# A change to a kernel

A Trainium2 kernel in Tile for eight cores. Each change is traced through the code before it is run; then its result is given, and at the end why.

## The inputs

From the reference program:

~~~python
D_MODEL = 2048
BATCH = 1
SEQ = 256
DEPTH = 1
N_MEM = 256
CONV_WIDTH = D_MODEL // 2
CONV_K = 3
HG_HEADS = 8
HG_KEY_DIM = 128
HG_VAL_DIM = D_MODEL // 2 // HG_HEADS
HG_FWIDTH = HG_HEADS * HG_KEY_DIM
HG_VWIDTH = HG_HEADS * HG_VAL_DIM
HG_CHUNK = 64
LOG_TINY = 1e-30
MEM_HEADS = 4
MEM_HEAD_DIM = D_MODEL // 2 // MEM_HEADS
MEM_WIDTH = MEM_HEADS * MEM_HEAD_DIM
BRANCH_WIDTH = D_MODEL // 2
N_BRANCH = 3
FFN_DIM = 256 * (-(-8 * D_MODEL // (3 * 256)))
RMS_EPS = 1e-6
IN_SPLITS = [CONV_WIDTH, CONV_WIDTH, CONV_WIDTH,
             HG_FWIDTH, HG_FWIDTH, HG_VWIDTH, HG_VWIDTH,
             MEM_WIDTH,
             D_MODEL, D_MODEL, D_MODEL]
N_IN = sum(IN_SPLITS)
kernel_name = 'hybrid_conv_hgrn2_memxattn_block'
_drawn_inputs = setup_float32
def setup_float32(seed: int = 0) -> dict:
    key = jax.random.key(0)
    ks = jax.random.split(key, 20)
    def nrm(k, shape, scale):
        return jax.random.normal(k, shape, jnp.float32) * scale
    def gain(k):
        return 1.0 + nrm(k, (DEPTH, D_MODEL), 0.02)
    return {
        'x': nrm(ks[0], (BATCH, SEQ, D_MODEL), 1.0),
        'mem': nrm(ks[1], (BATCH, N_MEM, D_MODEL), 1.0),
        'w_in': nrm(ks[2], (DEPTH, D_MODEL, N_IN), D_MODEL ** -0.5),
        'conv_mix_w': nrm(ks[3], (DEPTH, CONV_K, CONV_WIDTH), CONV_K ** -0.5),
        'hg_lower_bounds': nrm(ks[4], (DEPTH, HG_FWIDTH), 0.1),
        'hg_norm_w': 1.0 + nrm(ks[5], (DEPTH, HG_VWIDTH), 0.02),
        'w_mem_kv': nrm(ks[6], (DEPTH, D_MODEL, 2 * MEM_WIDTH), D_MODEL ** -0.5),
        'w_branch': nrm(ks[7], (DEPTH, N_BRANCH, BRANCH_WIDTH, D_MODEL), BRANCH_WIDTH ** -0.5),
        'w_out': nrm(ks[8], (DEPTH, D_MODEL, D_MODEL), D_MODEL ** -0.5),
        'norm_mix_pre': gain(ks[9]),
        'norm_mix_post': gain(ks[10]),
        'norm_mem': gain(ks[11]),
        'norm_ffn_pre': gain(ks[12]),
        'norm_ffn_post': gain(ks[13]),
        'w_ffn_up': nrm(ks[14], (DEPTH, D_MODEL, 2 * FFN_DIM), D_MODEL ** -0.5),
        'conv_ffn_w': nrm(ks[15], (DEPTH, CONV_K, FFN_DIM), CONV_K ** -0.5),
        'conv_ffn_b': nrm(ks[16], (DEPTH, FFN_DIM), 0.01),
        'w_ffn_down': nrm(ks[17], (DEPTH, FFN_DIM, D_MODEL), FFN_DIM ** -0.5),
    }
def setup_float32(seed=0):
    import zlib
    import numpy as np
    out = dict(_drawn_inputs(seed))
    spreads = {}
    factors = {'hg_norm_w': 27.154,
     'norm_mix_post': 3.478,
     'norm_mem': 8.0,
     'norm_ffn_pre': 3.504,
     'norm_ffn_post': 16.631,
     'conv_ffn_b': 24.296}
    for name, (base, spread) in spreads.items():
        noise = np.random.default_rng([zlib.crc32(name.encode()), seed]).standard_normal(out[name].shape)
        drawn = base * np.exp(spread * noise) if base else spread * noise
        out[name] = __import__('jax').numpy.asarray(drawn.astype(out[name].dtype))
    for name, factor in factors.items():
        out[name] = (out[name] * factor).astype(out[name].dtype)
    return out
def setup_inputs():
    return {k: jnp.asarray(v).astype(jnp.bfloat16) for k, v in setup_float32(0).items()}
~~~

## The kernel

This version passes the check below. Parts that the changes do not touch are left out, as marked.

~~~python
import numpy as np
import concourse.bass as bass
from concourse import mybir
from concourse.libnrt import CoreAddress, get_dma_mask_from_physical
F32 = mybir.dt.float32
BF = mybir.dt.bfloat16
U8 = mybir.dt.uint8
ACTF = mybir.ActivationFunctionType
ALU = mybir.AluOpType
AX = mybir.AxisListType
ALL = ("core_a", "core_b", "hbm")
GROUPS = [list(range(8))]
# ... lines 13 to 15 left out
def input_shard_spec():
    return {
        "mem": (None, ALL, None),
# ... lines 19 to 23 left out
        "conv_ffn_w": (None, None, ALL),
        "conv_ffn_b": (None, ALL),
        "w_ffn_down": (None, ALL, None),
    }
def _consts():
    import ml_dtypes
    p = np.arange(128)
    ident = np.eye(128, dtype=np.float32)
    ones = np.full((128, 128), 1.0 / 128, np.float32)
    cb = np.concatenate([ident, ones], 1).astype(ml_dtypes.bfloat16)
    blk = (p[:, None] // 8 == p[None, :] // 8).astype(np.float32) / 2048.0
    blk4 = (p[:, None] // 4 == p[None, :] // 4).astype(np.float32) / 2048.0
    blk = np.concatenate([blk4, blk], 1)
    j, i = p[:, None], p[None, :]
    masks = []
    for w in (64, 32, 16, 8, 4, 2):
        m = (j // (2 * w) == i // (2 * w)) & (j % (2 * w) < w) & (i % (2 * w) >= w)
# ... lines 41 to 48 stand in the diff
    out = outs[0]
    cb_np, blk_np, mk_np = _consts()
    d_cb = nc.inline_tensor(cb_np, name="c_idones")
    d_blk = nc.inline_tensor(blk_np, name="c_blk")
    d_mk = nc.inline_tensor(mk_np, name="c_masks")
    pid = SP.snap(SP.partition_id())
    hd = SP.snap(pid // 2)
    parity = SP.snap(pid % 2)
    w_in = ins["w_in"][0]
    w_mkv = ins["w_mem_kv"][0]
    w_up = ins["w_ffn_up"][0]
    w_br = ins["w_branch"][0]
    w_out = ins["w_out"][0]
    w_dn = ins["w_ffn_down"][0]
# ... lines 63 to 69 stand in the diff
        pp = st.enter_context(tc.psum_pool(name="pp", bufs=8))
        st.enter_context(tc.manual_schedule(engines={mybir.EngineType.PE, mybir.EngineType.Activation, mybir.EngineType.DVE}))
        def ps(shape, dt=F32):
# ... lines 73 to 93 stand in the diff
        GP.memset(stf[:], 0.0)
        GP.memset(fo[:], 1.0)
        GP.memset(sc[:], 0.0)
        GP.memset(u[:, 0:2], 0.0)
        def cvec(val, nm):
            t = cp.tile([128, 1], F32, name=nm)
            V.memset(t[:], val)
            return t
        epst, two50, ln50, mhalf = cvec(EPS, "epst"), cvec(2.0 ** -50, "two50"), cvec(-50.0 * LN2, "ln50"), cvec(-0.5, "mhalf")
        zero = cvec(0.0, "zero")
# ... lines 104 to 111 stand in the diff
                                  reason="few bulk loads in flight")
            bulk.append(i)
        def chunk(name):
            return wp.tile([128, 16, 256], BF, name=name, tag="w")
        def cols(name, src, off):
            t = chunk(name)
            r = src[:, bass.ds(off, 256)].rearrange("(k p) n -> p k n", p=128)
            for h in range(2):
# ... lines 120 to 144 stand in the diff
            t = cp.tile([128, 256], BF, name="r_" + name)
            src = ins[name][0:1, :].rearrange("o (g c) -> o g c", g=8).to_broadcast([16, 8, 256])
            SP.dma_start(out=t[:], in_=src)
            gains[name] = t
        xres = cp.tile([128, 2, 256], BF, name="xres")
        for t in range(2):
            SP.dma_start(out=xres[:, t, :],
                         in_=ins["x"][0, bass.ds(pid * 16 + 128 * t, 16), :].rearrange("t (g c) -> (t g) c", g=8))
        wBr = []
        for b in range(3):
            t = chunk("wBr%d" % b) if b != 1 else wBr[0]
            o = 8 if b == 1 else 0
            load(t[:, o:o + 8, :], w_br[b].rearrange("(k p) n -> p k n", p=128))
            wBr.append(t)
        wO = chunk("wO")
# ... lines 160 to 190 stand in the diff
        kT = cp.tile([128, 2, 256], BF, name="kT")
        qT = cp.tile([128, 2, 256], BF, name="qT")
        yr = [cp.tile([128, 8, 256], BF, name="yr%d" % b) for b in range(3)]
        mixr = [cp.tile([128, 8, 256], BF, name="mixr%d" % t) for t in range(2)]
        h2r = [cp.tile([128, 8, 16, 16], BF, name="h2r%d" % t) for t in range(2)]
        mT = xp.tile([128, 8, 16, 32], BF, name="mT", tag="x8")
        hold = tc.collective(replica_groups=GROUPS, sems=13, shared_outs=[
            t[:] for t in [mT, rF, rI, rQ, rG, rV, rCB, rCC, rCV, kT, qT] + yr + mixr + h2r])
        cc = hold.__enter__()
        def pair_send(slot, sends, arrive):
            sem = cc.sems[slot]
            for arm in tc.SwitchCoreId([mybir.EngineType.Pool], n=128):
                phys = arm.pa.phys
                for dst, src, j in sends(phys % 2):
                    to = CoreAddress.from_physical(phys - phys % 2 + j)
                    cc.remote_dma(dst, src, remote_sem=sem, pid=to.pnc, routing_id=to.rid,
                                  dma_engine_mask=get_dma_mask_from_physical(phys, phys - phys % 2 + j))
            cc.wait_inc(sem, 32, acquire=[t for t in arrive])
        def halves(e, even, odd):
            return lambda par: [((odd if par else even)[:], e[:, j, :], j) for j in range(2)]
        junk = big([128, 2048], BF, "junk")
        def trans(src, dst, gain, h, t, eng):
            pt = ps([128, 8, 128], BF)
            for k in range(8):
                kk = 8 * h + k
                PE.transpose(pt[:, k, :], src[:, t, 128 * kk:128 * (kk + 1)], ident)
            if eng is V:
                V.tensor_tensor(dst[:, 8 * h:8 * h + 8, 128 * t:128 * (t + 1)], pt[:],
                                gain[:, 8 * h:8 * h + 8].unsqueeze(2).to_broadcast([128, 8, 128]), ALU.mult)
            else:
# ... lines 221 to 232 stand in the diff
        trans(xin, hT, gx, 1, 0, V)
        ssm = cp.tile([128, 1], F32, name="ssm")
        rm = cp.tile([128, 1], F32, name="rm")
# ... lines 236 to 241 stand in the diff
        S.activation(rm[:], rm[:], ACTF.Exp, scale=-0.5)
# ... lines 243 to 258 stand in the diff
                            gm.rearrange("p (q k) -> p k q", q=4)[:, k, :].unsqueeze(1).to_broadcast([128, 32, 4]),
                            ALU.mult)
# ... lines 261 to 270 stand in the diff
        V.reciprocal(lb[:, 2:3], lb[:, 1:2])
        V.tensor_tensor(lb[:, 3:4], lb[:, 1:2], lb[:, 2:3], ALU.mult)
        V.tensor_tensor(lb[:, 4:5], lb[:, 3:4], lb[:, 3:4], ALU.subtract)
        V.tensor_scalar(lb[:, 4:5], lb[:, 4:5], 0.0, 1.0, ALU.max, ALU.min)
        V.tensor_scalar(lb[:, 5:6], lb[:, 4:5], TINY, None, ALU.add)
        V.tensor_scalar(lb[:, 6:7], lb[:, 4:5], -1.0, 1.0, ALU.mult, ALU.add)
        V.tensor_tensor(lb[:, 7:8], lb[:, 5:6], lb[:, 6:7], ALU.add)
        def proj2(w, rhs):
            p = ps([128, 2, 256])
            for c in range(2):
                for k in range(16):
                    PE.matmul(p[:, c, :], lhsT=w[:, k, 128 * c:128 * c + 128], rhs=rhs(k), start=(k == 0), stop=(k == 15))
            return p
        def xk(k):
            return hT[:, k, :]
        def scaled(p, dt):
            e = big([128, 2, 256], dt, "e") if dt == F32 else t2.tile([128, 2, 256], dt, name="e")
            V.tensor_tensor(e[:], p[:], Rx[:].unsqueeze(1).to_broadcast([128, 2, 256]), ALU.mult)
            return e
        p1 = proj2(wP1, xk)
        pr = ps([128, 256])
        PE.matmul(pr[:], lhsT=onesf[:], rhs=dg[:].rearrange("p a b -> p (a b)"), start=True, stop=True)
        Rx = cp.tile([128, 256], F32, name="Rx")
        S.copy(Rx[:], pr[:])
        e1 = scaled(p1, F32)
        pair_send(0, halves(e1, rF, rI), [rF[:], rI[:]])
        p2 = proj2(wP2, xk)
        e2 = scaled(p2, BF)
        pair_send(1, halves(e2, rQ, rG), [rQ[:], rG[:]])
        def t1(nm, shape=(128, 256), dt=F32):
            return tp.tile(list(shape), dt, name=nm)
        def silu_a(z):
            zc = t2.tile([128, 256], F32, name="zc", tag="f1", bufs=4)
            V.tensor_scalar(zc[:], z, -40.0, None, ALU.max)
            S.activation(zc[:], zc[:], ACTF.Exp, scale=-1.0)
            S.activation(zc[:], zc[:], ACTF.Ln, bias=1.0)
            S.activation(zc[:], zc[:], ACTF.Exp, scale=-1.0)
            return zc
        ef, Lf, l2, sg, kt, lf, bt = [t1(n) for n in ("ef", "Lf", "l2", "sg", "kt", "lf", "bt")]
        V.tensor_scalar(ef[:], rF[:], -75.0, None, ALU.max)
        S.activation(ef[:], ef[:], ACTF.Exp, scale=-1.0)
        S.activation(Lf[:], ef[:], ACTF.Ln, bias=two50[:], scale=2.0 ** -50)
        S.activation(l2[:], ef[:], ACTF.Ln, bias=lb[:, 7:8], scale=lb[:, 5:6])
        V.scalar_tensor_tensor(lf[:], l2[:], -50.0 * LN2, Lf[:], ALU.add, ALU.subtract)
        for c in range(2):
            s = slice(128 * c, 128 * c + 128)
            V.tensor_tensor_scan(bt[:, s], lf[:, s], zero[:].to_broadcast([128, 128]), 0.0, ALU.add, ALU.add)
        S.activation(sg[:], Lf[:], ACTF.Exp, bias=ln50[:], scale=-1.0)
        odd = lf[:].rearrange("p (n h) -> p n h", h=2)[:, :, 1]
# ... lines 320 to 329 stand in the diff
            xv = X[:, l, :].rearrange("p (n h w) -> p n h w", h=2, w=w)
            ref = bv[:, :, 0, w - 1:w].to_broadcast([128, nb, w])
            V.tensor_tensor(xv[:, :, 0, :], ref, bv[:, :, 0, :], ALU.subtract)
            V.tensor_tensor(xv[:, :, 1, :], bv[:, :, 1, :], ref, ALU.subtract)
        def pair_gram(l, w):
            def vw(t):
                return t.rearrange("p (n h w) -> p n h w", h=2, w=w)
            xv, gv = vw(X[:, l, :]), vw(G[:, l, :])
# ... lines 338 to 344 stand in the diff
            decay(l, LW[l])
        V.tensor_scalar(X[:, 6, 0:128], bt[:, 0:128], -1.0, bt[:, 127:128], ALU.mult, ALU.add)
        V.tensor_copy(X[:, 6, 128:256], bt[:, 128:256])
        S.activation(X[:, 4:7, :], X[:, 4:7, :], ACTF.Exp)
# ... lines 349 to 377 stand in the diff
            p = ps([128, 2, 128], BF)
            for t in range(2):
                PE.transpose(p[:, t, :], src[:, 128 * t:128 * t + 128], ident)
            S.copy(dst[:], p[:])
        tok_major(rIb, vt)
        sct = t1("sct", (128, 128), BF)
        for l0 in range(0, 8, 2):
            pg = ps([128, 2, 2, 128])
            for l in (l0, l0 + 1):
                if l == 7:
                    PE.matmul(pg[:, 1, 0, :], lhsT=G[:, 6, 0:128], rhs=G[:, 6, 128:256], start=True, stop=True)
                    continue
                for c in range(2):
                    s = slice(128 * c, 128 * c + 128)
                    if l < 6:
                        PE.matmul(pg[:, l - l0, c, :], lhsT=G[:, l, s], rhs=G[:, l, s], start=True, stop=True)
                    else:
                        PE.matmul(pg[:, 0, c, :], lhsT=qb[:, 1, s], rhs=qb[:, 0, s], start=True, stop=True)
            for l in (l0, l0 + 1):
# ... lines 397 to 403 stand in the diff
            sl = slice(128 * tok, 128 * tok + 128)
            p = ps([128, 128])
            for k in range(16):
                PE.matmul(p[:], lhsT=wG[b][:, k, 128 * c:128 * c + 128], rhs=hT[:, k, sl], start=(k == 0), stop=(k == 15))
            V.tensor_tensor(zg[:, b, c, :], p[:], Rx[:, sl], ALU.mult)
        zg0 = tp.tile([128, 3, 2, 128], F32, name="zg")
        gate(zg0, 0, 0, 0)
        pscs = []
        for t in range(2):
            psc = ps([128, 256])
            for c in range(2):
                PE.matmul(psc[:], lhsT=qT[:, c, 128 * t:128 * t + 128], rhs=kT[:, c, :], start=(c == 0), stop=(c == 1))
            pscs.append(psc)
        gate(zg0, 0, 1, 0)
        pes = []
        for t in range(2):
            mx = t2.tile([128, 1], F32, name="mx")
            V.reduce_max(mx[:], pscs[t][:], axis=AX.X)
            V.tensor_scalar(mx[:], mx[:], -1.0 / 16, None, ALU.mult)
            pe_ = t2.tile([128, 256], F32, name="pe_", tag="f1", bufs=4)
            sm = t2.tile([128, 1], F32, name="sm")
            S.activation(pe_[:], pscs[t][:], ACTF.Exp, bias=mx[:], scale=1.0 / 16, accum_out=sm[:])
            pes.append((pe_, sm))
        po = ps([128, 256])
        PE.matmul(po[:, 0:128], lhsT=vt[:, 0, :], rhs=sc[:, 0, :], start=True, stop=True)
        PE.matmul(po[:, 128:256], lhsT=vt[:, 0, :], rhs=sct[:], start=True, stop=False)
        PE.matmul(po[:, 128:256], lhsT=vt[:, 1, :], rhs=sc[:, 1, :], start=False, stop=True)
        osq = t1("osq", dt=BF)
        S.activation(osq[:], po[:], ACTF.Square)
# ... lines 433 to 443 stand in the diff
            V.reciprocal(sm[:], sm[:])
            pb = t2.tile([128, 256], BF, name="pb", tag="hb", bufs=3)
            V.tensor_scalar(pb[:], pe_[:], sm[:], None, ALU.mult)
            pbs.append(pb)
        V.tensor_tensor(ro[:], ro[:], sgg[:], ALU.mult)
        yb = t1("yb", dt=BF)
        V.scalar_tensor_tensor(yb[:], po[:], par[:, 36:37], ro[:], ALU.mult, ALU.mult)
        def gather_y(b, src):
# ... lines 452 to 468 stand in the diff
                PE.transpose(ptp[:, m, 128 * t:128 * t + 128], pbs[t][:, 128 * m:128 * m + 128], ident)
        S.copy(pT[:], ptp[:])
        gate(zg0, 2, 0, 0)
        pym = ps([128, 256])
        for m in range(2):
            PE.matmul(pym[:], lhsT=mv[:, m, :], rhs=pT[:, m, :], start=(m == 0), stop=(m == 1))
        ym = t1("ym", dt=BF)
# ... lines 476 to 484 stand in the diff
                sizes=dict(S=8, t=16, g=8, c=256))
            cc.wait_inc(cc.sems[slot], n, acquire=[rr])
        def sum_parts(rr):
            pm = ps([128, 256])
            for r in range(8):
                PE.matmul(pm[:], lhsT=ident, rhs=rr[:, r, :], start=(r == 0), stop=(r == 7))
            return pm
        def rstd_a(v):
            sq = t2.tile([128, 256], BF, name="sqj", tag="hb", bufs=3)
            ss = t2.tile([128, 1], F32, name="ssq")
            S.activation(sq[:], v, ACTF.Square, accum_out=ss[:])
            return ss
        def rstd_b(ss):
            pr = ps([128, 1])
            PE.matmul(pr[:], lhsT=blk[:, 1, :], rhs=ss[:], start=True, stop=True)
            r = t2.tile([128, 1], F32, name="rsd")
# ... lines 501 to 507 stand in the diff
            for b in (1, 0, 2):
                for k in range(8):
                    w = wBr[b][:, (8 if b == 1 else 0) + k, 128 * c:128 * c + 128]
                    PE.matmul(pb_[:, b, :], lhsT=w, rhs=yr[b][:, k, ts], start=(k == 0), stop=(k == 7))
            pr = t2.tile([128, 3, 128], F32, name="mpr")
            V.scalar_tensor_tensor(pr[:], gt[t][:, :, c, :], 1.0, pb_[:], ALU.add, ALU.mult)
            V.tensor_tensor(pr[:, 0, :], pr[:, 0, :], pr[:, 1, :], ALU.add)
            V.tensor_tensor(mg[:, c, :], pr[:, 0, :], pr[:, 2, :], ALU.add)
        def mix_out(mg):
            part = big([128, 2048], BF, "part")
            pos = []
            for n in range(4):
                po_ = ps([128, 512])
                PE.matmul(po_[:], lhsT=mg[:, 0, :], rhs=wOv[:, 0, 512 * n:512 * n + 512], start=True, stop=False)
                pos.append(po_)
            for n in range(4):
                PE.matmul(pos[n][:], lhsT=mg[:, 1, :], rhs=wOv[:, 1, 512 * n:512 * n + 512], start=False, stop=True)
                if n % 2 == 0:
                    S.mul(part[:, 512 * n:512 * n + 512], pos[n][:], 0.5)
                else:
                    V.tensor_scalar(part[:, 512 * n:512 * n + 512], pos[n][:], 0.5, None, ALU.mult)
            return part
        def chain1(t, part):
# ... lines 531 to 536 left out
            m = t2.tile([128, 256], F32, name="rsm", tag="f1", bufs=4)
            V.scalar_tensor_tensor(m[:], pm[:], r[:], gains["norm_mix_post"][:], ALU.mult, ALU.mult)
            V.tensor_tensor(x1[:, t, :], m[:], xres[:, t, :], ALU.add)
            ss2 = rstd_a(x1[:, t, :])
            yield
            r2 = rstd_b(ss2)
            h2 = t2.tile([128, 256], BF, name="h2", tag="hb", bufs=3)
            V.scalar_tensor_tensor(h2[:], x1[:, t, :], r2[:], gains["norm_ffn_pre"][:], ALU.mult, ALU.mult)
            yield
            pt = ps([128, 2, 128], BF)
            for c in range(2):
                PE.transpose(pt[:, c, :], h2[:, 128 * c:128 * c + 128], ident)
            hs = t2.tile([128, 8, 2, 16], BF, name="hs")
            V.tensor_copy(hs[:, :, 0, :], pt[:, 0, :].rearrange("p (t g) -> p g t", g=8))
            S.copy(hs[:, :, 1, :], pt[:, 1, :].rearrange("p (t g) -> p g t", g=8))
            n = cc.remote_dma_broadcast_einops(
                h2r[t][:].rearrange("p r k t -> p r (k t)"), hs[:].rearrange("p g c t -> p (g c t)"),
                remote_sem=cc.sems[10 + t], repeat="R p f -> S p R f")
            cc.wait_inc(cc.sems[10 + t], n, acquire=[h2r[t][:]])
            yield
        mg0 = t2.tile([128, 2, 128], BF, name="mg")
        merge_c(0, 0, mg0)
        merge_c(0, 1, mg0)
        psf = ps([128, 64], BF)
        PE.transpose(psf[:], stf[:], ident[0:64, 0:64])
        fpar = cp.tile([128, 64], F32, name="fpar")
# ... lines 563 to 623 stand in the diff
            send_parts(part, ffnr[:, t, :, :], t)
            yield
            pm = sum_parts(ffnr[:, t, :, :])
            ss = rstd_a(pm[:])
            yield
            r = rstd_b(ss)
            m = t2.tile([128, 256], F32, name="rsm", tag="f1", bufs=4)
            V.scalar_tensor_tensor(m[:], pm[:], r[:], gains["norm_ffn_post"][:], ALU.mult, ALU.mult)
            fo_ = t2.tile([128, 256], BF, name="fin", tag="hb", bufs=3)
            V.tensor_tensor(fo_[:], m[:], x1[:, t, :], ALU.add)
            n = cc.remote_dma_broadcast_einops(fr[:, t, :, :], fo_[:], remote_sem=cc.sems[2 + t], repeat="R p f -> S p R f")
            cc.wait_inc(cc.sems[2 + t], n, acquire=[fr[:, t, :, :]])
            SP.dma_start(out=out[0, 128 * t:128 * t + 128, :].rearrange("(R t) (g c) -> (t g) R c", R=8, g=8),
                         in_=fr[:, t, :, :])
            yield
        up_half(0, lambda i: next(ch1) if i in (3, 5, 7, 9) else None)
        hold.__exit__(None, None, None)
        hold = tc.collective(replica_groups=GROUPS, sems=4, shared_outs=[ffnr[:], fr[:]])
        cc = hold.__enter__()
        c20 = chain2(0, down_half(0))
        next(c20)
        up_half(1, lambda i: next(c20) if i in (3, 5) else None)
        c21 = chain2(1, down_half(1))
        for _ in range(3):
            next(c21)
        hold.__exit__(None, None, None)
~~~

## The check

Each version is built for the chip and then run in the instruction-level simulator with its race detector on. The run must end, and the outputs must be finite and agree with the reference within bounds. A version can fail by a data race, a semaphore race, a deadlock, NaN or inf, wrong values, a read of memory that it has not written, or a refusal by the build. The simulator fills memory that was never written with NaN and refuses most reads of bytes that still belong to an earlier tile. Tile gives a tile its slot at its first write; tiles of one tag take their slots in the order in which the code first writes them, while other ready work may be reordered; a deadlock over slots is found when the kernel is built. The race detector takes semaphore waits and drains, with what follows from them, as order. Queue order serves between TensorE's matmuls and transposes, except in the row-tile case below; on another engine it does not order a compute instruction's write after an earlier compute instruction's read, whatever the distance. It also counts as data races, when nothing orders them, two engines on one PSUM bank and 32-partition quadrant, reads included; two matmuls from different row tiles of one tiling mode into one bank and quadrant; and two Pool instructions in which different Q7 cores both read or both write the same 16 partitions, the cores being counted from each operand's start partition. A wait on an engine's compute instruction covers its earlier compute instructions. Most reads of SBUF or PSUM bytes last written under another tensor's name are refused, padding included.

## Change 1, to the kernel above

~~~diff
--- before.py
+++ after.py
@@ -41,8 +41,7 @@
         masks.append(m)
     masks.append((j // 2 == i // 2) & (j <= i))
     mk = np.stack(masks, 1).astype(np.uint8)
-    mk = np.repeat(mk[:, :, None, :], 2, axis=2)
-    return cb, blk.astype(np.float32), np.ascontiguousarray(mk.reshape(128, 7 * 256))
+    return cb, blk.astype(np.float32), np.ascontiguousarray(mk.reshape(128, 7 * 128))
 def kernel(tc, ins, outs):
     nc = tc.nc
     V, S, PE, GP, SP = nc.vector, nc.scalar, nc.tensor, nc.gpsimd, nc.sync
@@ -63,7 +62,7 @@
     import contextlib
     with contextlib.ExitStack() as st:
         cp = st.enter_context(tc.sbuf_pool(name="cp", bufs=1))
-        wp = st.enter_context(tc.sbuf_pool(name="wp", bufs=7))
+        wp = st.enter_context(tc.sbuf_pool(name="wp", bufs=9))
         xp = st.enter_context(tc.sbuf_pool(name="xp", bufs=2))
         tp = st.enter_context(tc.sbuf_pool(name="tp", bufs=1))
         t2 = st.enter_context(tc.sbuf_pool(name="t2", bufs=2))
@@ -73,21 +72,28 @@
             return pp.tile(shape, dt, name="ps", tag="ps")
         def big(shape, dt, nm):
             return tp.tile(shape, dt, name=nm, tag="rr", bufs=3)
-        stgA = cp.tile([32, 128], BF, name="stgA")
-        S.dma_start(out=stgA[0:16, :], in_=ins["norm_mix_pre"][0].rearrange("(k p) -> k p", p=128))
+        warm = cp.tile([128, 512], BF, name="warm")
+        V.memset(warm[:], 0.0)
+        def keep_warm(n, w=512):
+            p = ps([128, 512])
+            for _ in range(n):
+                PE.matmul(p[:, 0:w], lhsT=warm[:, 0:128], rhs=warm[:, 0:w], start=True, stop=True)
+        keep_warm(8)
         idones = cp.tile([128, 256], BF, name="idones")
         S.dma_start(out=idones[:], in_=d_cb[:, :])
         ident, ones = idones[:, 0:128], idones[:, 128:256]
+        stgA = cp.tile([16, 128], BF, name="stgA")
+        S.dma_start(out=stgA[:], in_=ins["norm_mix_pre"][0].rearrange("(k p) -> k p", p=128))
         S.preload_act_table_set("natural_log_exp_and_others")
-        S.dma_start(out=stgA[16:32, :], in_=ins["norm_mem"][0].rearrange("(k p) -> k p", p=128))
         blk = cp.tile([128, 2, 128], F32, name="blk")
-        masks = cp.tile([128, 7, 2, 128], U8, name="masks")
+        masks = cp.tile([128, 7, 128], U8, name="masks")
         stg = cp.tile([64, 128], BF, name="stg")
         stf = cp.tile([64, 128], BF, name="stf")
-        fo = tp.tile([128, 2, 256], F32, name="fo")
+        fo = tp.tile([128, 2, 256], F32, name="fo", tag="fo")
         sc = tp.tile([128, 2, 128], BF, name="sc")
         u = tp.tile([128, 258], F32, name="u")
         GP.memset(stg[:], 0.0)
+        GP.dma_start(out=stg[16:32, :], in_=ins["norm_mem"][0].rearrange("(k p) -> k p", p=128))
         GP.dma_start(out=stg[35:36, :], in_=ins["hg_lower_bounds"][:, :])
         GP.dma_start(out=stg[32:35, :], in_=ins["conv_mix_w"][0])
         GP.dma_start(out=stg[36:37, :], in_=ins["hg_norm_w"][:, :])
@@ -104,8 +110,12 @@
         onesf = cp.tile([128, 128], F32, name="onesf")
         V.memset(onesf[:], 1.0)
         bulk = []
-        def load(dst, src):
+        def load(dst, src, after=None):
             i = SP.dma_start(out=dst, in_=src)
+            if after is not None:
+                tc.add_manual_dep(i.ins, after.ins.name,
+                                  mybir.DependencyInfo(mybir.DependencyClass.Sync, mybir.DependencyReason.DATA),
+                                  reason="behind an exchange")
             if len(bulk) >= 3:
                 tc.add_manual_dep(i.ins, bulk[-3].ins.name,
                                   mybir.DependencyInfo(mybir.DependencyClass.Sync, mybir.DependencyReason.DATA),
@@ -120,25 +130,28 @@
                 load(t[:, 8 * h:8 * h + 8, :], r[:, 8 * h:8 * h + 8, :])
             return t
         xin = xp.tile([128, 2, 2048], BF, name="xin", tag="x8")
-        load(xin[:, 0, :], ins["x"][0, 0:128, :])
-        memo = cp.tile([128, 512], BF, name="memo")
-        SP.dma_start(out=memo[:], in_=ins["mem"][0].rearrange("t (q c) -> (t q) c", q=4))
-        load(xin[:, 1, :], ins["x"][0, 128:256, :])
+        memo = tp.tile([128, 512], BF, name="memo", tag="m1")
+        for t in range(2):
+            for h in range(2):
+                load(xin[:, t, 1024 * h:1024 * h + 1024], ins["x"][0, 128 * t:128 * t + 128, 1024 * h:1024 * h + 1024])
+            if t == 0:
+                SP.dma_start(out=memo[:], in_=ins["mem"][0].rearrange("t (q c) -> (t q) c", q=4))
         SP.dma_start(out=blk[:].rearrange("p a b -> p (a b)"), in_=d_blk[:, :])
         wP1 = cols("wP1", w_in, hd * 256 + parity * 1024 + 4096)
         wP2 = cols("wP2", w_in, hd * 256 + parity * 3072 + 3072)
+        wP5 = cols("wP5", w_in, hd * 256 + parity * 1024 + 1024)
         wP3 = cols("wP3", w_mkv, hd * 256 + parity * 1024)
         wP4 = cols("wP4", w_in, (1 - parity) * 7168 + hd * 256)
-        wP5 = cols("wP5", w_in, hd * 256 + parity * 1024 + 1024)
-        SP.dma_start(out=masks[:].rearrange("p a b c -> p (a b c)"), in_=d_mk[:, :])
+        SP.dma_start(out=masks[:].rearrange("p a c -> p (a c)"), in_=d_mk[:, :])
         wG = [cols("wG0", w_in, pid * 256 + 8192)]
-        for i in range(3):
-            SP.dma_start(out=stf[5 * i:5 * i + 5, :],
-                         in_=ins["conv_ffn_w"][0][i, 0:640].rearrange("(k p) -> k p", p=128))
+        cw, cbias = ins["conv_ffn_w"][0], ins["conv_ffn_b"]
+        SP.dma_start(out=stf[0:9, :].rearrange("(i k) p -> i k p", i=3), in_=cw[:, 0:384].rearrange("i (k p) -> i k p", k=3))
+        SP.dma_start(out=stf[9:15, :].rearrange("(i k) p -> i k p", i=3), in_=cw[:, 448:704].rearrange("i (k p) -> i k p", k=2))
+        SP.dma_start(out=stf[15:18, 0:64], in_=cw[:, 384:448])
         wG.append(cols("wG1", w_in, pid * 256 + 8192 + 2048))
-        SP.dma_start(out=stf[15:18, 0:64], in_=ins["conv_ffn_w"][0][:, 640:704])
-        SP.dma_start(out=stf[18:23, :], in_=ins["conv_ffn_b"][0, 0:640].rearrange("(k p) -> k p", p=128))
-        SP.dma_start(out=stf[23:24, 0:64], in_=ins["conv_ffn_b"][0:1, 640:704])
+        SP.dma_start(out=stf[18:21, :], in_=cbias[0, 0:384].rearrange("(k p) -> k p", p=128))
+        SP.dma_start(out=stf[21:23, :], in_=cbias[0, 448:704].rearrange("(k p) -> k p", p=128))
+        SP.dma_start(out=stf[23:24, 0:64], in_=cbias[0:1, 384:448])
         wG.append(cols("wG2", w_in, pid * 256 + 8192 + 4096))
         gains = {}
         for name in ("norm_mix_post", "norm_ffn_pre", "norm_ffn_post"):
@@ -160,31 +173,6 @@
         wOv = wO[:].rearrange("p a b -> p (a b)").rearrange("p (k n) -> p k n", k=2)
         for k in range(2):
             load(wOv[:, k, :], w_out[128 * k:128 * (k + 1), :])
-        upr = w_up.rearrange("(k p) n -> p k n", p=128)
-        def up_load(dst, c0, n):
-            for h in range(2):
-                load(dst[:, 8 * h:8 * h + 8, :], upr[:, 8 * h:8 * h + 8, bass.ds(pid * 704 + c0, n)])
-        wU0, wU1, wU2, wU3 = [chunk("wU%d" % i) for i in range(4)]
-        wU4 = cp.tile([128, 16, 384], BF, name="wU4")
-        up_load(wU2[:, :, 0:192], 512, 192)
-        load(wU2[:, :, 192:256], upr[:, :, bass.ds(pid * 704 + 5632 + 640, 64)])
-        up_load(wU0, 0, 256)
-        up_load(wU3, 5632, 256)
-        up_load(wU1, 256, 256)
-        up_load(wU4, 5632 + 256, 384)
-        wUt = []
-        for t_ in (wU0, wU1, wU2, wU3):
-            wUt += [t_[:, :, 0:128], t_[:, :, 128:256]]
-        wUt += [wU4[:, :, 128 * i:128 * i + 128] for i in range(3)]
-        wD = []
-        for c in range(3):
-            t = chunk("wD%d" % c)
-            tv = t[:].rearrange("p a b -> p (a b)").rearrange("p (k n) -> p k n", k=2)
-            for k in range(2):
-                r0 = 256 * c + 128 * k
-                n = min(128, 704 - r0)
-                load(tv[0:n, k, :], w_dn[r0:r0 + n, :])
-                wD.append(tv[:, k, :])
         rF = cp.tile([128, 256], F32, name="rF")
         rI = cp.tile([128, 256], F32, name="rI")
         rQ, rG, rV, rCB, rCC, rCV = [cp.tile([128, 256], BF, name="r" + n) for n in ("Q", "G", "V", "CB", "CC", "CV")]
@@ -221,12 +209,11 @@
                 for k in range(8):
                     kk = 8 * h + k
                     S.activation(dst[:, kk, 128 * t:128 * (t + 1)], pt[:, k, :], ACTF.Copy, scale=gain[:, kk:kk + 1])
-        pstA = ps([128, 32], BF)
-        PE.transpose(pstA[:], stgA[:], ident[0:32, 0:32])
-        gx = cp.tile([128, 32], F32, name="gx")
+        pstA = ps([128, 16], BF)
+        PE.transpose(pstA[:], stgA[:], ident[0:16, 0:16])
+        gx = cp.tile([128, 16], F32, name="gx")
         V.tensor_copy(gx[:], pstA[:])
-        gm = gx[:, 16:32]
-        hT = cp.tile([128, 16, 256], BF, name="hT")
+        hT = tp.tile([128, 16, 256], BF, name="hT", tag="hT")
         ssx = cp.tile([128, 2], F32, name="ssx")
         S.activation(junk[:], xin[:, 0, :], ACTF.Square, accum_out=ssx[:, 0:1])
         trans(xin, hT, gx, 0, 0, V)
@@ -236,6 +223,7 @@
         S.activation(junk[:, 0:512], memo[:], ACTF.Square, accum_out=ssm[:])
         S.activation(junk[:], xin[:, 1, :], ACTF.Square, accum_out=ssx[:, 1:2])
         trans(xin, hT, gx, 0, 1, V)
+        trans(xin, hT, gx, 1, 1, V)
         prm = ps([128, 1])
         PE.matmul(prm[:], lhsT=blk[:, 0, :], rhs=ssm[:], start=True, stop=True)
         S.activation(rm[:], prm[:], ACTF.Ln, bias=epst[:])
@@ -243,16 +231,17 @@
         rt = cp.tile([128, 2], F32, name="rt")
         S.activation(rt[:], ssx[:], ACTF.Ln, bias=epst[:], scale=1.0 / 2048)
         S.activation(rt[:], rt[:], ACTF.Exp, scale=-0.5)
-        trans(xin, hT, gx, 1, 1, S)
-        mnb = cp.tile([128, 512], BF, name="mnb")
+        mnb = tp.tile([128, 512], BF, name="mnb", tag="m2")
         V.tensor_scalar(mnb[:], memo[:], rm[:], None, ALU.mult)
-        dg = tp.tile([128, 2, 128], F32, name="dg")
-        for t in range(2):
-            V.tensor_scalar(dg[:, t, :], ident, rt[:, t:t + 1], None, ALU.mult)
+        pst = ps([128, 64], BF)
+        PE.transpose(pst[:], stg[:], ident[0:64, 0:64])
+        par = cp.tile([128, 64], F32, name="par")
+        V.tensor_copy(par[:], pst[:])
+        gm = par[:, 16:32]
         pmt = ps([128, 4, 128], BF)
         for k in range(4):
             PE.transpose(pmt[:, k, :], mnb[:, 128 * k:128 * k + 128], ident)
-        ms = cp.tile([128, 16, 32], BF, name="ms")
+        ms = tp.tile([128, 16, 32], BF, name="ms", tag="m3")
         for k in range(4):
             V.tensor_tensor(ms[:].rearrange("p (q k) t -> p k t q", q=4)[:, k, :, :],
                             pmt[:].rearrange("p k (t q) -> p k t q", q=4)[:, k, :, :],
@@ -261,10 +250,9 @@
         n_ = cc.remote_dma_broadcast_einops(mT[:].rearrange("p r k t -> p r (k t)"), ms[:].rearrange("p k t -> p (k t)"),
                                             remote_sem=cc.sems[12], repeat="R p f -> S p R f")
         cc.wait_inc(cc.sems[12], n_, acquire=[mT[:]])
-        pst = ps([128, 64], BF)
-        PE.transpose(pst[:], stg[:], ident[0:64, 0:64])
-        par = cp.tile([128, 64], F32, name="par")
-        V.tensor_copy(par[:], pst[:])
+        dg = tp.tile([128, 2, 128], F32, name="dg")
+        for t in range(2):
+            V.tensor_scalar(dg[:, t, :], ident, rt[:, t:t + 1], None, ALU.mult)
         lb = cp.tile([128, 8], F32, name="lb")
         V.tensor_tensor(lb[:, 0:1], par[:, 35:36], par[:, 35:36], ALU.subtract)
         S.activation(lb[:, 1:2], lb[:, 0:1], ACTF.Exp)
@@ -320,10 +308,10 @@
         fov = fo[:].rearrange("p a (n h) -> p a n h", h=2)
         S.activation(fov[:, 0, :, 1], odd, ACTF.Exp)
         S.activation(fov[:, 1, :, 1], odd, ACTF.Exp, scale=-1.0)
-        p3 = proj2(wP3, lambda k: mT[:, :, k, :])
+        p5 = proj2(wP5, xk)
         zq = silu_a(rQ[:])
         X = tp.tile([128, 7, 256], F32, name="X", tag="X")
-        G = t1("G", (128, 7, 256), BF)
+        G = tp.tile([128, 7, 256], BF, name="G", tag="G")
         def decay(l, w):
             nb = 128 // w
             bv = bt[:].rearrange("p (n h w) -> p n h w", h=2, w=w)
@@ -338,7 +326,11 @@
             V.tensor_tensor(gv[:, :, 0, :], xv[:, :, 0, :], vw(kt[:])[:, :, 0, :], ALU.mult)
             V.tensor_tensor(gv[:, :, 1, :], xv[:, :, 1, :], vw(qt[:])[:, :, 1, :], ALU.mult)
         LW = (64, 32, 16, 8, 4, 2)
-        for l in range(4):
+        decay(0, 64)
+        decay(1, 32)
+        e5 = scaled(p5, BF)
+        pair_send(4, halves(e5, rCC, rCV), [rCC[:], rCV[:]])
+        for l in (2, 3):
             decay(l, LW[l])
         S.activation(X[:, 0:4, :], X[:, 0:4, :], ACTF.Exp)
         for l in range(4, 6):
@@ -349,29 +341,32 @@
         V.scalar_tensor_tensor(kt[:], ef[:], lb[:, 6:7], sg[:], ALU.mult, ALU.mult)
         qt = t1("qt")
         V.scalar_tensor_tensor(qt[:], rQ[:], 128.0 ** -0.5, zq[:], ALU.mult, ALU.mult)
+        p3 = proj2(wP3, lambda k: mT[:, :, k, :])
         e3 = t2.tile([128, 2, 256], BF, name="e")
         S.copy(e3[:], p3[:])
         pair_send(2, lambda p: [(rV[:], e3[:, j, :], j) if p else
                                 (kT[:].rearrange("p a b -> p (a b)"), e3[:].rearrange("p a b -> p (a b)"), j)
                                 for j in range(2)], [kT[:], rV[:]])
-        for l in range(4):
-            pair_gram(l, LW[l])
+        GP.tensor_tensor(u[:, 2:258], rCV[:], rCC[:], ALU.mult)
+        cv = t1("cv")
+        cu = t1("cu")
+        for i in range(3):
+            GP.tensor_tensor((cu if i else cv)[:], u[:, i:i + 256], par[:, 32 + i:33 + i].to_broadcast([128, 256]), ALU.mult)
+            if i:
+                GP.tensor_tensor(cv[:], cv[:], cu[:], ALU.add)
+        for l in range(7):
+            pair_gram(l, LW[l] if l < 6 else 128)
         p4 = proj2(wP4, xk)
+        rIb = t1("rIb", dt=BF)
+        S.copy(rIb[:], rI[:])
+        qb = t1("qb", (128, 2, 256), BF)
+        V.tensor_tensor(qb[:, 0, :], qt[:], fo[:, 0, :], ALU.mult)
+        V.tensor_tensor(qb[:, 1, :], kt[:], fo[:, 1, :], ALU.mult)
+        zs = silu_a(rG[:])
         e4 = scaled(p4, BF)
         pair_send(3, lambda p: [(rCB[:], e4[:, j, :], j) if p else
                                 (qT[:].rearrange("p a b -> p (a b)"), e4[:].rearrange("p a b -> p (a b)"), j)
                                 for j in range(2)], [qT[:], rCB[:]])
-        for l in range(4, 7):
-            pair_gram(l, LW[l] if l < 6 else 128)
-        qb = t1("qb", (128, 2, 256), BF)
-        V.tensor_tensor(qb[:, 0, :], qt[:], fo[:, 0, :], ALU.mult)
-        V.tensor_tensor(qb[:, 1, :], kt[:], fo[:, 1, :], ALU.mult)
-        rIb = t1("rIb", dt=BF)
-        S.copy(rIb[:], rI[:])
-        zs = silu_a(rG[:])
-        p5 = proj2(wP5, xk)
-        e5 = scaled(p5, BF)
-        pair_send(4, halves(e5, rCC, rCV), [rCC[:], rCV[:]])
         vt = t1("vt", (128, 2, 128), BF)
         mv = t1("mv", (128, 2, 128), BF)
         def tok_major(src, dst):
@@ -397,7 +392,7 @@
                 if l == 7:
                     S.copy(sct[:], pg[:, 1, 0, :])
                 else:
-                    V.copy_predicated(sc[:], masks[:, l, :, :], pg[:, l - l0, :, :])
+                    V.copy_predicated(sc[:], masks[:, l, :].unsqueeze(1).to_broadcast([128, 2, 128]), pg[:, l - l0, :, :])
         tok_major(rV, mv)
         gt = [cp.tile([128, 3, 2, 128], BF, name="gt%d" % t) for t in range(2)]
         def gate(zg, b, c, tok):
@@ -433,11 +428,11 @@
         gate(zg0, 1, 0, 0)
         pn = ps([128, 256])
         PE.matmul(pn[:], lhsT=ones, rhs=osq[:], start=True, stop=True)
-        ro = t1("ro")
+        ro = tp.tile([128, 256], F32, name="ro", tag="m1")
         S.activation(ro[:], pn[:], ACTF.Ln, bias=epst[:])
         S.activation(ro[:], ro[:], ACTF.Exp, scale=-0.5)
         S.preload_act_table_set("gelu_apprx_tanh_and_others")
-        sgg = t1("sgg")
+        sgg = tp.tile([128, 256], F32, name="sgg", tag="m2")
         V.scalar_tensor_tensor(sgg[:], rG[:], 1.0, zs[:], ALU.mult, ALU.mult)
         pbs = []
         for pe_, sm in pes:
@@ -452,17 +447,12 @@
             sem = cc.sems[5 + b]
             n = cc.remote_dma_broadcast_einops(yr[b][:], src[:], remote_sem=sem, repeat="R p f -> S p R f")
             cc.wait_inc(sem, n, acquire=[yr[b][:]])
-        V.tensor_tensor(u[:, 2:258], rCV[:], rCC[:], ALU.mult)
-        cv = t1("cv")
-        V.tensor_scalar(cv[:], u[:, 0:256], par[:, 32:33], None, ALU.mult)
-        V.scalar_tensor_tensor(cv[:], u[:, 1:257], par[:, 33:34], cv[:], ALU.mult, ALU.add)
-        V.scalar_tensor_tensor(cv[:], u[:, 2:258], par[:, 34:35], cv[:], ALU.mult, ALU.add)
         ya = t1("ya", dt=BF)
-        V.tensor_tensor(ya[:], rCB[:], cv[:], ALU.mult)
+        GP.tensor_tensor(ya[:], rCB[:], cv[:], ALU.mult)
+        gather_y(0, ya)
         gather_y(1, yb)
-        gather_y(0, ya)
         gate(zg0, 1, 1, 0)
-        pT = t1("pT", (128, 2, 256), BF)
+        pT = tp.tile([128, 2, 256], BF, name="pT", tag="m3")
         ptp = ps([128, 2, 256], BF)
         for t in range(2):
             for m in range(2):
@@ -476,9 +466,42 @@
         S.copy(ym[:], pym[:])
         gather_y(2, ym)
         gate(zg0, 2, 1, 0)
+        zg1 = tp.tile([128, 3, 2, 128], F32, name="zg1")
+        gate(zg1, 0, 0, 1)
+        gate(zg1, 0, 1, 1)
         S.activation(gt[0][:], zg0[:], ACTF.Tanh, scale=0.5)
         gb = tp.tile([128, 6, 258], F32, name="gb", tag="X")
         GP.memset(gb[:, :, 0:2], 0.0)
+        upr = w_up.rearrange("(k p) n -> p k n", p=128)
+        wUx = [wp.tile([128, 4, 768], BF, name="wUx%d" % q, tag="w") for q in range(4)]
+        wUg = chunk("wUg")
+        wUv = [wp.tile([128, 8, 384], BF, name="wUv%d" % q, tag="w") for q in range(2)]
+        def up_load(dst, k0, nk, c0, n, after=None):
+            load(dst, upr[:, k0:k0 + nk, bass.ds(pid * 704 + c0, n)], after)
+        def up_x(q, after=None):
+            up_load(wUx[q][:, :, 0:448], 4 * q, 4, 0, 448, after)
+            up_load(wUx[q][:, :, 448:768], 4 * q, 4, 5632 + 384, 320, after)
+        def up_g(after=None):
+            for h in range(2):
+                up_load(wUg[:, 8 * h:8 * h + 8, :], 8 * h, 8, 448, 256, after)
+        def up_v(after=None):
+            for h in range(2):
+                up_load(wUv[h][:], 8 * h, 8, 5632, 384, after)
+        FT = [(384, 64, 15, 1, 23), (448, 128, 9, 2, 21), (576, 128, 10, 2, 22),
+              (0, 128, 0, 3, 18), (128, 128, 1, 3, 19), (256, 128, 2, 3, 20)]
+        def up_w(c0, value, k):
+            if value:
+                return wUv[k // 8][:, k % 8, c0:c0 + 128] if c0 < 384 else wUx[k // 4][:, k % 4, c0 + 64:c0 + 192]
+            return wUx[k // 4][:, k % 4, c0:c0 + 128] if c0 < 448 else wUg[:, k, c0 - 448:c0 - 320]
+        wD = []
+        def down_load(c, after=None):
+            t = chunk("wD%d" % c) if c < 2 else tp.tile([128, 16, 256], BF, name="wD2", tag="hT")
+            tv = t[:].rearrange("p a b -> p (a b)").rearrange("p (k n) -> p k n", k=2)
+            for k in range(2):
+                r0, n = FT[2 * c + k][:2]
+                load(tv[0:n, k, :], w_dn[r0:r0 + n, :], after)
+                wD.append(tv[:, k, :])
+        up_x(0)
         def send_parts(part, rr, slot):
             n = cc.remote_dma_broadcast_einops(
                 rr, part[:], remote_sem=cc.sems[slot], rearrange="R (S t) (g c) -> S (t g) R c",
@@ -501,7 +524,7 @@
             V.tensor_scalar(r[:], pr[:], EPS, None, ALU.add)
             GP.tensor_tensor(r[:], r[:], mhalf[:], ALU.pow)
             return r
-        x1 = cp.tile([128, 2, 256], F32, name="x1")
+        x1 = tp.tile([128, 2, 256], F32, name="x1", tag="fo")
         def merge_c(t, c, mg):
             ts = slice(128 * t, 128 * t + 128)
             pb_ = ps([128, 3, 128])
@@ -563,61 +586,65 @@
         ch = chain1(0, mix_out(mg0))
         next(ch)
         V.tensor_copy(fpar[:], psf[:])
-        zg1 = tp.tile([128, 3, 2, 128], F32, name="zg")
-        for b in range(3):
+        for q in (1, 2, 3):
+            up_x(q, cc.last_trigger)
+        for b in (1, 2):
             for c in range(2):
                 gate(zg1, b, c, 1)
-                if (b, c) != (0, 0) and (b, c) != (0, 1):
+                if (b, c) != (1, 0):
                     next(ch)
         S.activation(gt[1][:], zg1[:], ACTF.Tanh, scale=0.5)
         mg1 = t2.tile([128, 2, 128], BF, name="mg")
         merge_c(1, 0, mg1)
         merge_c(1, 1, mg1)
+        next(ch)
+        up_g(cc.last_trigger)
+        up_v()
         ch1 = chain1(1, mix_out(mg1))
         next(ch1)
+        for c in range(3):
+            down_load(c, cc.last_trigger)
         ffnr = xp.tile([128, 2, 8, 256], BF, name="ffnr", tag="x8")
         fr = xp.tile([128, 2, 8, 256], BF, name="fr", tag="x8")
-        act = cp.tile([128, 2, 6, 128], BF, name="act")
-        def tap(n, i, c):
-            j = 15 + i if c == 5 else 5 * i + c
-            return fpar[0:n, j:j + 1]
-        def up_tile(t, c):
+        act = tp.tile([128, 2, 6, 128], BF, name="act", tag="G")
+        def up_tile(t, c0, value):
             p = ps([128, 128])
             for k in range(16):
-                PE.matmul(p[:].rearrange("p (r t) -> p r t", r=8), lhsT=wUt[c][:, k, :],
+                PE.matmul(p[:].rearrange("p (r t) -> p r t", r=8), lhsT=up_w(c0, value, k),
                           rhs=h2r[t][:, :, k, :], start=(k == 0), stop=(k == 15))
             return p
         def up_half(t, between):
             b0 = 128 * t
-            for i_, c in enumerate((5, 0, 1, 2, 3, 4)):
-                n = 64 if c == 5 else 128
-                p = up_tile(t, c)
+            for c, (c0, n, tap0, step, bias) in enumerate(FT):
+                p = up_tile(t, c0, False)
                 S.copy(gb[0:n, c, 2 + b0:130 + b0], p[0:n, :])
                 cv_ = t2.tile([128, 128], F32, name="cvf", tag="f1", bufs=4)
-                S.activation(cv_[0:n, :], p[0:n, :], ACTF.Identity, bias=fpar[0:n, 18 + c:19 + c], scale=tap(n, 2, c))
+                def tap(i):
+                    return fpar[0:n, tap0 + step * i:tap0 + step * i + 1]
+                S.activation(cv_[0:n, :], p[0:n, :], ACTF.Identity, bias=fpar[0:n, bias:bias + 1], scale=tap(2))
                 for i in (1, 0):
-                    V.scalar_tensor_tensor(cv_[0:n, :], gb[0:n, c, b0 + i:b0 + i + 128], tap(n, i, c), cv_[0:n, :],
+                    V.scalar_tensor_tensor(cv_[0:n, :], gb[0:n, c, b0 + i:b0 + i + 128], tap(i), cv_[0:n, :],
                                            ALU.mult, ALU.add)
                 ge = t2.tile([128, 128], F32, name="ge", tag="f1", bufs=4)
                 S.activation(ge[0:n, :], cv_[0:n, :], ACTF.Gelu_apprx_tanh)
-                between(2 * i_)
-                if c == 5:
-                    V.tensor_tensor(act[0:64, t, 5, :], p[64:128, :], ge[0:64, :], ALU.mult)
+                between(2 * c)
+                if n == 64:
+                    V.tensor_tensor(act[0:64, t, c, :], p[64:128, :], ge[0:64, :], ALU.mult)
                 else:
-                    pv = up_tile(t, 6 + c)
+                    pv = up_tile(t, c0, True)
                     V.tensor_tensor(act[:, t, c, :], pv[:], ge[:], ALU.mult)
-                    between(2 * i_ + 1)
+                    between(2 * c + 1)
         def down_half(t):
             part = big([128, 2048], BF, "part")
             pds = [ps([128, 512]) for _ in range(4)]
-            for i, c in enumerate((5, 0, 1, 2, 3, 4)):
-                q = 64 if c == 5 else 128
+            for c in range(6):
+                q = FT[c][1]
                 for n in range(4):
                     PE.matmul(pds[n][:], lhsT=act[0:q, t, c, :], rhs=wD[c][0:q, 512 * n:512 * n + 512],
-                              start=(i == 0), stop=(i == 5))
-                    if i == 5 and n % 2 == 0:
+                              start=(c == 0), stop=(c == 5))
+                    if c == 5 and n % 2 == 0:
                         S.copy(part[:, 512 * n:512 * n + 512], pds[n][:])
-                    elif i == 5:
+                    elif c == 5:
                         V.tensor_copy(part[:, 512 * n:512 * n + 512], pds[n][:])
             return part
         def chain2(t, part):
~~~

### Trace

1. Hunks in order.
 - Masks lose their duplicated axis: 7×128 columns, constant and tile `masks`.
 - `wp` goes from 7 to 9 slots.
 - `warm` and `keep_warm(8)` are new. `stgA` shrinks to 16 rows, and `norm_mem` goes to `stg[16:32]`. `fo` gets a tag.
 - `load` gains `after`. `xin` loads in four pieces, `wP5` moves ahead of `wP3`, and the `stf` rows are re-laid.
 - FFN weight loads move later as `wUx`, `wUg`, `wUv`, `wD`.
 - `gm` comes from `par`. `dg` moves later, and `hT`, `memo`, `mnb`, `ms` move to tagged `tp` slots.
 - `p5` and slot 4 run before `p3`. The conv product moves to Pool. Grams are merged into one loop, and `copy_predicated` takes a broadcast mask.
 - `ro`, `sgg`, `pT`, `x1`, `act`, `wD2` reuse slots. `zg1` is its own tile. `FT` drives taps, up and down projections.

2. Masks: `np.stack(masks, 1)` is (128, 7, 128), reshaped to 896 columns, and `masks` is [128,7,128]. The read `masks[:, l, :].unsqueeze(1).to_broadcast([128, 2, 128])` repeats one row for both c, as the repeat did. The zero step is in a free dim, so the partition dim stays at one row. Values agree.

3. Start: `V.memset(warm[:], 0.0)` precedes the eight matmuls on finite zeros, all into one bank with `start=True`. Nobody reads it. The next user of that bank is eight tiles later, and the release depends only on TensorE. This closes.

4. `stg`: `GP.memset(stg[:])` covers 64 rows, then rows 16–31 receive `norm_mem` (2048 = 16×128). The other rows written are 32–36, so nothing overlaps. `par` is copied before `gm = par[:, 16:32]`, and `gm` is first read in the `ms` loop after that. `gx` has 16 columns, and `trans` reads at most `gx[:, 8:16]`. `dg` is written before the `pr` matmul that reads it. All closed.

5. Space, bytes per partition.
 - `cp`: 48128, including yr 12288, mixr 8192, h2r 8192, gt 3072.
 - `wp`: 9×8192 = 73728. `xp`: 16384.
 - `tp`: fo 2048, sc 512, u 1056, rr 12288, m1–m3 3072, hT 8192, dg 1024, seven gates 7168, X 7168, G 3584, qt 1024, cv and cu 2048, rIb 512, qb 1024, vt and mv 1024, sct 256, zg0 and zg1 6144, four bf16 tiles 2048, which is 60192.
 - `t2`: 13056.
 - Total 211488, against about 208 KiB. The change itself adds about 64. It fits by about 1.3 KiB; the few left-out lines cannot be added.

6. `wp` slots in first-write order: wP1, wP2, wP5, wP3, wP4, wG0, wG1, wG2, wBr0 fill nine. wBr2 takes wP1's, wO wP2's, wUx0 wP5's, wUx1 wP3's, wUx2 wP4's, wUx3 wG0's.
 Is wG0 free by then? Its last use is `gate(zg1, 0, 1, 1)`, now before `up_x(0)`, so yes.
 wUg takes wG1's, wUv0 wG2's, both free after the b = 1, 2 gates. wUv1 and wD0 take the two branch slots, free after `merge_c(1, 1, mg1)`. wD1 takes wO's, free after `mix_out(mg1)`. Each wU and wD load is written after the last reader in code order, and the readers of wP1 and wP2 depend on no load of wBr2 or wO, so no cycle forms. Tile bytes 6144 or 8192 fit in 8192.

7. `after`: `up_x(1..3)` wait on the trigger sent in the first `next(ch)`. That needs `part`, wO and the branch weights, all loaded earlier. `up_g` waits on the h2 broadcast and `down_load` on the second `send_parts`. None of those sends needs a weight loaded behind it. The body of `cc.last_trigger` is not printed.

8. Generator counts. Before, `ch` advanced 1+4 times; now it is 1, then three at (1,1), (2,0), (2,1), then one more, again five. `ch1` advances once and at i = 3, 5, 7, 9. The new loop calls `between` with 0, 2, 3, 4, …, 11, so all four occur. h2r[0] is acquired before `up_half(0)`.

9. `FT` first trip (384, 64, 15, 1, 23): `up_w` takes wUx columns 384:512, which are gate 384:448 then value 384:448. So `p[64:128]` is the value. Taps are rows 15–17 and bias row 23, loaded from columns 384:448.
 Second trip (448): wUg 0:128; value at wUx 512:640, and wUx column 448+x holds value 384+x, so 448. Taps 9, 11, 13; bias 21.
 Last trip (256): wUx 256:384, wUv 256:384, taps 2, 5, 8, bias 20.
 `wD[c]` is loaded from `FT[c]` rows; `act` for c = 0 is written and read on 64 partitions only. All agree.

10. `stf[0:9, :].rearrange("(i k) p -> i k p", i=3)` gives an SBUF destination with [3 rows, 3], [1 row, 3], [1, 128]. Does k step partitions in a non-leading dim? As written, yes. The Trainium skill's DMA page warns that such a pattern builds but lands inside one partition's row. Here the rows are 3i+k, so i and k together are exactly [1 row, 9], and the pattern can fold to one partition dim. The split can then sit only on the DRAM side. The `gains` load pairs a [128,256] tile with a [16,8,256] source, so the two sides need not share one dim split. Whether this DMA is lowered folded, or the simulator follows flat addressing, is not printed. Either way of reading it that keeps the named rows gives the intended data; the literal unfolded chip reading would not. This stays open as the main risk.

11. Pool conv: `GP.tensor_tensor(u[:, 2:258], rCV[:], rCC[:], ALU.mult)` has only SBUF operands, all from partition 0. So each Q7 core stays on its own 16 partitions. `u[:, 0:2]` was zeroed. Trip 0 writes `cv`; trips 1 and 2 write `cu`, then add. The second `cu` write follows a read of `cu`; these are plain tile accesses, and Tile supplies that wait. The sum is u[i:i+256]·par[32+i], as before. `pair_send(4, …)` precedes it with its acquire on rCC and rCV. Slots 0–4 each have their own semaphore, used once, so the reordering mixes no counts.

12. Reused slots. `ro` over `memo`: memo's readers (Square, mnb) are long past. `sgg` over `mnb`: read by the transposes. `pT` over `ms`: ms is a broadcast source, and its release depends on that DMA as an accessor. `x1` over `fo`: last read in `qb`. `act` over `G`: last read by the gram matmuls. `wD2` over `hT`: the last read is `gate(zg1, 2, 1, 1)`, before `down_load`. Sizes fit: 1024, 1024, 1024, 2048, 3072 in 3584, 8192. Reads stay inside written bytes.

13. Weighing: weights, taps, slots, yields and semaphores all agree. The riskiest new access is the `stf` view of step 10; the row numbering 3i+k, contiguous over partitions, closes it if the view is folded or flat. A literal reading would give misplaced taps, hence wrong values or stray bytes. Next is the thin space margin. The forecast is a pass, with that view as the reservation.

Verdict before the run: it passes the check (chance of passing: 68 in 100).

### Result

The version read memory that it had not written, or went out of bounds.

~~~text
concourse.bass_interp.WorkerFailure: Worker process crashed during simulation: 1 (exit code 1), 2 (exit code 1), 3 (exit code 1), 4 (exit code 1), 5 (exit code 1), 6 (exit code 1), 7 (exit code 1), 8 (exit code 1)
Worker 1 raised ValueError: stf_135: access pattern [[384, 3], [1, 384]] at element offset 0, with 2-byte elements, spans bytes [0, 768) of each partition, counted from the tensor's first byte there, but the tensor's bytes there are [0, 256). On trn2 a run past the end does not wrap into the next partition: it lands on whatever is allocated after the tensor in the same one. Keep the access inside the tensor, or allocate one tensor that covers the whole range
(The other workers' errors are in this exception's `raised`, and on stderr.)
~~~

## Trying a fix

Step 10 found it for `stf[0:9, :]`: the message's [[384, 3], [1, 384]] is the unfolded reading, 768 bytes against a 256-byte row. The `stf[9:15, :]` line repeats the slip with two rows per group. Each `i` needs its own DMA, with rows on the leading dim.

~~~diff
--- before.py
+++ after.py
@@ -146,6 +146,7 @@
         wG = [cols("wG0", w_in, pid * 256 + 8192)]
         cw, cbias = ins["conv_ffn_w"][0], ins["conv_ffn_b"]
-        SP.dma_start(out=stf[0:9, :].rearrange("(i k) p -> i k p", i=3), in_=cw[:, 0:384].rearrange("i (k p) -> i k p", k=3))
-        SP.dma_start(out=stf[9:15, :].rearrange("(i k) p -> i k p", i=3), in_=cw[:, 448:704].rearrange("i (k p) -> i k p", k=2))
+        for i in range(3):
+            SP.dma_start(out=stf[3 * i:3 * i + 3, :], in_=cw[i, 0:384].rearrange("(k p) -> k p", p=128))
+            SP.dma_start(out=stf[9 + 2 * i:11 + 2 * i, :], in_=cw[i, 448:704].rearrange("(k p) -> k p", p=128))
         SP.dma_start(out=stf[15:18, 0:64], in_=cw[:, 384:448])
         wG.append(cols("wG1", w_in, pid * 256 + 8192 + 2048))
~~~

Each destination is now whole rows of 128 elements, as in the kernel before the change, and the rows stay 3i+k and 9+2i+k, which `FT` reads with steps 3 and 2. Four more small DMAs are added, with no new tile or space. The build had already finished, so slots and space held. What remains is a race or wrong value later in the large change that the early stop hid. Chance of passing: 82 in 100.

The patched version passed the check.

The pass confirms that plain row slices cure the fault at both places and that the check finds no second fault behind it; the patched version was not run on a chip. Nothing of the change is given up except the single DMA per group, since `FT` and its steps stay. One reading in the try is wrong: the printed pattern is not "the unfolded reading", because it has two dims, with k already joined to p. "Each `i` needs its own DMA" is too strict as well: the `gains` load keeps a plain SBUF slice and splits only its DRAM side within one DMA, a form that was not tried for `stf`.

## Why change 1 failed

The deciding rule is on the Trainium skill's DMA page: a DMA takes the partition from dim 0 only, and later steps stay inside that partition's row. Before the change `stf[5 * i:5 * i + 5, :]` kept to it. A chip would be harmed: the DMA builds and mis-addresses, running 512 bytes past the row in partitions 0, 3 and 6, while the other rows of `stf[0:9, :]` keep their zeros.

The trace in hindsight. Step 10 found the line and the right warning, then set it aside: "so i and k together are exactly [1 row, 9], and the pattern can fold to one partition dim". It assumed without checking that a fold joins i with k. In the printed view k's step of 128 elements equals p's extent, so k joins p just as well, and that fold leaves the partition too long a run. The warning cited names exactly a non-leading dim that steps whole partitions, and grants no exemption to rows that are consecutive.

The `gains` load that the step names shows the safe form: its destination is the plain `t[:]`, and only its DRAM source is split. It says nothing for a split destination. The old loads of `stf` kept to that form too.

Step 13 repeats the error with "closes it if the view is folded or flat". Step 9's taps match the intended row numbers, but the two split loads do not deliver all of rows 0 to 14. The slot order of step 6 and the generator counts of step 8 hold, and the patched version passes with those lines unchanged.

To carry over. When a DMA's SBUF side gains a `rearrange` that splits the row index, write out its step and count pairs: a later dim that steps whole rows runs along one partition, even where the rows are consecutive. Keep the SBUF side a plain row slice and split on the DRAM side or into several DMAs.
